# A change to a kernel

A Trainium2 kernel in Tile. Each change is traced through the code before it is run; then its result is given, and at the end why.

## The inputs

From the reference program:

~~~python
D_MODEL = 1024
BATCH = 1
SEQ = 1024
DEPTH = 1
DEC_BATCH = 8
DEC_SEQ = 4
PAST_LEN = 4096
PAGE_SIZE = 128
ATTN_WIDTH = D_MODEL // 2
HEAD_DIM = 64
N_HEADS = ATTN_WIDTH // HEAD_DIM
N_KV_HEADS = 2
GROUP = N_HEADS // N_KV_HEADS
KV_WIDTH = N_KV_HEADS * HEAD_DIM
WINDOW = 128
POOL_WIDTH = D_MODEL - ATTN_WIDTH
POOL_WINDOWS = (2, 4, 8, 16)
N_POOL_GROUPS = len(POOL_WINDOWS)
POOL_GROUP_WIDTH = POOL_WIDTH // N_POOL_GROUPS
POOL_STATE = max(POOL_WINDOWS) - 1
IN_WIDTH = ATTN_WIDTH + 2 * KV_WIDTH + POOL_WIDTH
MIX_WIDTH = ATTN_WIDTH + POOL_WIDTH
D_FF = ((8 * D_MODEL + 3 * 256 - 1) // (3 * 256)) * 256
PLE_DIM = 256
EPS = 1e-6
kernel_name = "hymba_pool_swa_sink_decoder_step"
_drawn_inputs = setup_inputs
def setup_inputs(seed: int = 0) -> dict:
    key = jax.random.key(seed)
    ks = jax.random.split(key, 24)
    f32 = jnp.float32
    def nrm(k, shape, scale):
        return jax.random.normal(k, shape, f32) * scale
    def gain(k, shape):
        return 1.0 + 0.1 * jax.random.normal(k, shape, f32)
    return {
        "x_prompt": nrm(ks[0], (BATCH, SEQ, D_MODEL), 1.0),
        "x_sample": nrm(ks[1], (DEC_BATCH, DEC_SEQ, D_MODEL), 1.0),
        "p_prompt": nrm(ks[2], (DEPTH, BATCH, SEQ, PLE_DIM), 1.0),
        "p_sample": nrm(ks[3], (DEPTH, DEC_BATCH, DEC_SEQ, PLE_DIM), 1.0),
        "cache_k": nrm(ks[4], (DEPTH, DEC_BATCH, WINDOW, N_KV_HEADS, HEAD_DIM), 1.0),
        "cache_v": nrm(ks[5], (DEPTH, DEC_BATCH, WINDOW, N_KV_HEADS, HEAD_DIM), 1.0),
        "state_pool": nrm(ks[6], (DEPTH, DEC_BATCH, POOL_STATE, POOL_WIDTH), 1.0),
        "norm_mix_pre": gain(ks[7], (DEPTH, D_MODEL)),
        "norm_mix_post": gain(ks[8], (DEPTH, D_MODEL)),
        "norm_ffn_pre": gain(ks[9], (DEPTH, D_MODEL)),
        "norm_ffn_post": gain(ks[10], (DEPTH, D_MODEL)),
        "w_in": nrm(ks[11], (DEPTH, D_MODEL, IN_WIDTH), D_MODEL ** -0.5),
        "w_out": nrm(ks[12], (DEPTH, MIX_WIDTH, D_MODEL), MIX_WIDTH ** -0.5),
        "attn_sinks": nrm(ks[13], (DEPTH, N_HEADS), 0.5),
        "w_pool": nrm(ks[14], (DEPTH, N_POOL_GROUPS, POOL_GROUP_WIDTH, POOL_GROUP_WIDTH), POOL_GROUP_WIDTH ** -0.5),
        "pool_scale": gain(ks[15], (DEPTH, POOL_WIDTH)),
        "w_gate": nrm(ks[16], (DEPTH, D_MODEL, D_FF), D_MODEL ** -0.5),
        "w_up": nrm(ks[17], (DEPTH, D_MODEL, D_FF), D_MODEL ** -0.5),
        "w_down": nrm(ks[18], (DEPTH, D_FF, D_MODEL), D_FF ** -0.5),
        "w_ple": nrm(ks[19], (DEPTH, PLE_DIM, D_MODEL), PLE_DIM ** -0.5),
        "w_ple_gate": nrm(ks[20], (DEPTH, D_MODEL, D_MODEL), D_MODEL ** -0.5),
    }
def setup_inputs(seed=0):
    import zlib
    import numpy as np
    out = dict(_drawn_inputs(seed))
    spreads = {}
    factors = {'attn_sinks': 8.0}
    for name, (base, spread) in spreads.items():
        noise = np.random.default_rng([zlib.crc32(name.encode()), seed]).standard_normal(out[name].shape)
        drawn = base * np.exp(spread * noise) if base else spread * noise
        out[name] = __import__('jax').numpy.asarray(drawn.astype(out[name].dtype))
    for name, factor in factors.items():
        out[name] = (out[name] * factor).astype(out[name].dtype)
    return out
~~~

## The kernel

This version passes the check below. Parts that the changes do not touch are left out, as marked.

~~~python
from contextlib import ExitStack
import numpy as np
import concourse.bass as bass
import concourse.tile as tile
from concourse import mybir
from concourse._compat import with_exitstack
from concourse.masks import make_identity
F32 = mybir.dt.float32
F32R = mybir.dt.float32r
AF = mybir.ActivationFunctionType
ALU = mybir.AluOpType
AX = mybir.AxisListType
P = 128
D = 1024
KC = D // P
SEQ = 1024
NDEC, DSEQ = 8, 4
T = SEQ + NDEC * DSEQ
G = 3
N = T // G
NS = (N,) * G
OFF = tuple(N * g for g in range(G + 1))
NX = N
TB = 3
WIN = 128
NB = SEQ // WIN
PW = (2, 4, 8, 16)
PST = 15
FFC = 22
SLAB = 2
NSLAB = FFC // SLAB
AHEAD = 5
LOOK = 4
PLE = 256
EPS = 1e-6
NEG = -1.0e30
UPRE = 16
UEXT = PST + DSEQ
ULEN = UPRE + SEQ + NDEC * UEXT
W_PAIRS = 4
W_RAW = 3
WARM = 8
A_SLOTS = 28
# ... lines 44 to 75 left out
):
    nc = tc.nc
    te, ve, se, ge = nc.tensor, nc.vector, nc.scalar, nc.gpsimd
    cpool = ctx.enter_context(tc.tile_pool(name="cpool", bufs=1))
    wpool = ctx.enter_context(tc.tile_pool(name="wpool", bufs=1))
    apool = ctx.enter_context(tc.tile_pool(name="apool", bufs=1))
    spool = ctx.enter_context(tc.tile_pool(name="spool", bufs=2))
    psum = ctx.enter_context(tc.tile_pool(name="psum", bufs=8, space=bass.MemoryType.PSUM))
    dpool = ctx.enter_context(tc.tile_pool(name="dpool", bufs=1, space=bass.MemoryType.DRAM))
    cnt = [0]
    def nm(s):
        cnt[0] += 1
        return f"{s}{cnt[0]}"
    def act_tile(shape, dt=F32, s="a"):
        return apool.tile(shape, dt, tag="a", bufs=A_SLOTS, name=nm(s))
    def half(g, dt=F32, s="h"):
        return act_tile([P, 4, NS[g]], dt, s)
    pinned = [False]
    def mt(out, src):
        ins = te.transpose(out, src, ident)
        if pinned[0]:
            tc.keep_in_program_order(ins)
    def mm(*args, **kw):
        ins = te.matmul(*args, **kw)
        if pinned[0]:
            tc.keep_in_program_order(ins)
    def bank():
        return psum.tile([P, 512], F32, tag="b", name=nm("b"))
    def tmp(n, s="t", dt=F32):
        return spool.tile([P, n], dt, tag="tmp", bufs=5, name=nm(s), padded_shape=[P, NX])
    def kept(s):
        return spool.tile([P, N], F32, tag="hk", bufs=4, name=nm(s))
    def const(shape, src=None, s="c", dt=F32):
        t = cpool.tile(shape, dt, name=nm(s))
        if src is not None:
            nc.scalar.dma_start(t, src)
        return t
    gn = const([P, 4, KC], gains)
    psc, skp, skd = const([P, 4]), const([P, 8]), const([P, 2])
    ident = const([P, P])
    make_identity(nc, ident)
    ones = const([P, P])
    ge.memset(ones, 1.0)
    ones_r = const([P, P], dt=F32R)
    ge.tensor_copy(ones_r, ones)
    epst = const([P, 1])
    ge.memset(epst, EPS)
    plan = []
    fixed = [False]
    def fix(ins):
        if fixed[0]:
            tc.keep_in_program_order(ins)
    def split(hi, lo, src):
        fix(se.copy(hi, src))
        fix(ve.tensor_tensor(lo, src, hi.bitcast(F32), op=ALU.subtract))
    raws, pairs = {}, {}
    def w_load(j, home=None):
        if j >= len(plan) or j in raws:
            return
        src, shape = plan[j]
        t = home(shape) if home else wpool.tile(shape, F32, tag="wr", bufs=W_RAW, name=nm("wr"))
        nc.sync.dma_start(t, src)
        raws[j] = t
    def w_tile(shape, s):
        return wpool.tile(shape, F32R, tag="wp", bufs=2 * W_PAIRS, name=nm(s))
    def w_split(j, home=None):
        if j >= len(plan) or j in pairs:
            return
        w_load(j)
        shape = plan[j][1]
        hi, lo = (home(shape, F32R) if home else w_tile(shape, s) for s in ("wh", "wl"))
        split(hi, lo, raws[j])
        pairs[j] = (hi, lo)
    def weights(j, ahead=W_PAIRS - 1):
        for i in range(j, j + ahead + 1):
            w_split(i)
            w_load(i + 1)
        return pairs[j]
    def add_plan(src, shape):
        plan.append((src, shape))
        return len(plan) - 1
    U0 = [add_plan(w_in[6 + c], [P, KC, P]) for c in range(4)]
    WK = add_plan(w_in[0], [P, KC, P])
    WV = add_plan(w_in[1], [P, KC, P])
    WQ = [add_plan(w_in[2 + c], [P, KC, P]) for c in range(4)]
    WOP = [add_plan(w_out_a[1, j], [P, 4, 256]) for j in range(2)]
    WOA, WO = [], []
    for _ in range(2):
        WOA.append([add_plan(w_out_a[0, j], [P, 4, 256]) for j in range(2)])
        WO.append([None] * 4 + [add_plan(w_out_b[m], [P, KC, P]) for m in range(4)])
    FIRST2 = tuple(range(NSLAB - 2 * AHEAD, NSLAB, 2))
    WALK = [(s, (2,)) for s in FIRST2]
    WALK += [(s, (0, 1) if s in FIRST2 else (0, 1, 2)) for s in range(NSLAB)]
    LAST2 = len(WALK) - 1
    ITEMS = []
    def item(kind, *js):
        ITEMS.append((kind, js))
        return len(ITEMS) - 1
    def direct_item(src, shape):
        return item("direct", add_plan(src, shape))
    WGU, WD = [], []
    def down_at(n, i):
        if not n or 2 not in WALK[n - 1][1]:
            return ()
        if 2 in WALK[n][1]:
            return () if i else (0, 1)
        return (i,)
    for n, (s, gs) in enumerate(WALK):
# ... lines 184 to 198 left out
    SETS = [list(range(i, min(i + 2, NSLAB))) for i in range(0, NSLAB, 2)]
    QUARTER = {"P1": "11", "P2": "12", "P4": "22"}
    FIVE, TWO = ("P1", "P4", "P2", "S3", "S2"), ("S1", "S4")
    OPERAND = {"P1": "B11", "P2": "B21", "P4": "T4", "S2": "T2", "S3": "T3", "S1": "T1", "S4": "B22"}
    STEPS = [(k, (0, 1)) for k in FIVE + TWO]
    STEPS += [(k, at) for at in ((2, 3), (4, 5)) for k in FIVE]
    STEPS += [(k, (2, 3, 4, 5)) for k in TWO]
    SUMS_AT = ["P2", "P2"] + ["P4"] * 4
    WDN = {}
    for k, at in STEPS:
        for e in at:
            WDN[k, e] = item("quarter" if k in QUARTER else "dsum", k, e, at if e == at[-1] else ())
    WPE = [[], []]
    def plan_ple(n, m):
        wp = direct_item(w_ple[m // 4], [P, 2, 512]) if m % 4 == 0 else WPE[n][-1][0]
        WPE[n].append((wp, direct_item(w_pg[m], [P, KC, P])))
    for m in range(KC):
        plan_ple(0, m)
    PAIRS = ((1, 0), (3, 2), (5, 4), (7, 6))
    W1 = {a: WPE[0][a] if a == KC - 1 else None for a, _ in PAIRS}
    wp1 = WPE[0][-1][0]
    wp0 = None
    for a in (5, 3, 1):
        if a == 3:
            wp0 = item("home", add_plan(w_ple[0], [P, 2, 512]))
        W1[a] = (wp0 if a < 4 else wp1), direct_item(w_pg[a], [P, KC, P])
    RAW2 = {}
    for a, b in PAIRS:
        ja = ITEMS[W1[a][1]][1][0] if a == 1 else add_plan(w_pg[a], [P, KC, P])
        RAW2[a] = ja, add_plan(w_pg[b], [P, KC, P])
    HALF = {1: item("half", RAW2[1][1])}
    W2 = {}
    for a, _ in PAIRS:
        if a < KC - 1:
            HALF[a + 2] = item("half", RAW2[a + 2][1])
        W2[a] = HALF[a], item("sums", *RAW2[a])
    made = {}
    until = [len(ITEMS)]
    quarters = {}
    def q_load(q, e):
        if (q, e) not in quarters:
            n = len(SETS[e])
            shape = [P, n, 512]
            if q == "11" and e > 1:
                t = wpool.tile(shape, F32, tag="wr", bufs=W_RAW, name=nm("wq"))
            else:
                t = act_tile(shape, s="wq")
            s0 = SETS[e][0]
            row, col = int(q[1]) - 1, int(q[0]) - 1
            nc.sync.dma_start(t, w_dn[s0 : s0 + n, col, :, row, :].rearrange("s p n -> p s n"))
            quarters[q, e] = t
        return quarters[q, e]
    def q_loads(kind, js):
        for q in {"P1": ("11",), "P4": ("22", "21"), "P2": ("12",)}.get(js[0], ()):
            q_load(q, js[1])
    def q_split(t):
        hl = w_tile(t.shape, "qh"), w_tile(t.shape, "ql")
        split(*hl, t)
        return hl
    def q_sum(k, e):
        out, a, b, op = {
            "S1": ("22", "21", "22", ALU.add),
            "S3": ("21", "11", "21", ALU.subtract),
            "S2": ("11", "22", "11", ALU.subtract),
            "S4": ("12", "12", "11", ALU.subtract),
        }[k]
        for i in range(len(SETS[e])):
            ge.tensor_tensor(*(q_load(q, e)[:, i, :] for q in (out, a, b)), op=op)
    def need(k, ahead=LOOK):
        for i in range(len(made), max(k + 1, min(k + ahead + 1, until[0]))):
            kind, js = ITEMS[i]
            if kind in ("direct", "home"):
                w_split(js[0], act_tile if kind == "home" else None)
                made[i] = pairs[js[0]]
            elif kind == "half":
                w_load(js[0])
                t = w_tile([P, KC, P], "w2")
                made[i] = t[:, 0:4, :], t[:, 4:8, :]
                split(*made[i], raws[js[0]][:, 4:8, :])
            elif kind == "quarter":
                made[i] = q_split(q_load(QUARTER[js[0]], js[1]))
                if js[0] == SUMS_AT[js[1]]:
                    for n in ("S1", "S3", "S2"):
                        for e in js[2]:
                            q_sum(n, e)
                if js[0] == "P2":
                    for e in js[2]:
                        q_sum("S4", e)
            elif kind == "dsum":
                out = {"S1": "22", "S3": "21", "S2": "11", "S4": "12"}[js[0]]
                made[i] = q_split(q_load(out, js[1]))
            else:
                for j in js:
                    w_load(j)
                made[i] = w_sums(*(raws[j] for j in js))
            for kind, js in ITEMS[i + 1 : i + 3]:
                if kind not in ("quarter", "dsum"):
                    for j in js:
                        w_load(j)
            for kind, js in ITEMS[i + 1 : i + 7]:
                if kind in ("quarter", "dsum"):
                    q_loads(kind, js)
        return made[k]
    def gemm(ps, ops, start=True, stop=True, onto=False):
        last = len(ops) - 1
        kw = dict(skip_group_check=True) if onto else {}
        start = start and not onto
        for i, (wh, wl, xh, xl) in enumerate(ops):
            mm(ps, wh, xh, start=start and i == 0, stop=False, **kw)
            mm(ps, wh, xl, start=False, stop=False, **kw)
            mm(ps, wl, xh, start=False, stop=stop and i == last, **kw)
    def ops8(w, xs):
        wh, wl = w
        return [
            (wh[:, k, :], wl[:, k, :], xs[k // 4][0][:, k % 4, :], xs[k // 4][1][:, k % 4, :])
            for k in range(KC)
        ]
    ordered = [True]
    def order(ins):
        if ordered[0]:
            tc.keep_in_program_order(ins)
    def rstd_steps(acc, wait=14, even=False):
        n = acc.shape[1]
        at = (0, P, n - P)
        sm = bank()
        for i, lo in enumerate(at + at[2:] * even):
            mm(sm[:, i : i + 1], acc[:, lo : lo + P], ones[:, 0:1], start=True, stop=True)
        sd = spool.tile([P, TB], F32, tag="sd", name=nm("sd"))
        se.activation(sd, sm[:, :TB], AF.Sqrt, bias=epst, scale=1.0 / D)
        ve.reciprocal(sd, sd)
        hl = spool.tile([P, 2, TB], F32R, tag="hl", name=nm("hl"))
        ve.tensor_copy(hl[:, 0], sd)
        ve.tensor_tensor(hl[:, 1], sd, hl[:, 0].bitcast(F32), op=ALU.subtract)
        dg = spool.tile([P, 2, 3 * P], F32R, tag="dg", name=nm("dg"))[:, :, :n]
# ... lines 333 to 339 left out
        )
        dg2 = lambda: ve.tensor_tensor(
            dg[:, :, 2 * P :],
            ident[:, P - rest :].unsqueeze(1).to_broadcast([P, 2, rest]),
# ... lines 344 to 349 left out
        ps = bank()
        for h in range(2):
            mm(ps[:, :n], ones_r, dg[:, h], start=h == 0, stop=h == 1)
        return ps[:, :n]
    def acc_tile(g):
        return spool.tile([P, NS[g]], F32, tag=f"acc{g}", bufs=1, name=nm("acc"))
    def sum_halves(sqs, g):
        a, b = sqs
        add = ve.tensor_tensor(a, a, b, op=ALU.add)
        if g == 1:
            order(add)
        ve.tensor_tensor(a[:, 0:2, :], a[:, 0:2, :], a[:, 2:4, :], op=ALU.add)
        acc = acc_tile(g)
        ve.tensor_tensor(acc, a[:, 0, :], a[:, 1, :], op=ALU.add)
        return acc
    def bc4(r):
        return r.unsqueeze(1).to_broadcast([P, 4, r.shape[1]])
    def load(dst, src, by=None):
        tc.keep_in_program_order((by or nc.sync).dma_start(dst, src))
    warm = bank()
    for _ in range(WARM):
        te.matmul(warm[:, :P], ones, ones, start=True, stop=True)
    xr = {}
    def x_load(g, h, parts=(4,)):
        xr[g, h] = half(g, s="xr")
        c = 0
        for n in parts:
            load(xr[g, h][:, c : c + n, :], x[:, 4 * h + c : 4 * h + c + n, OFF[g] : OFF[g + 1]])
            c += n
    xs, acc1, r1 = [[None] * 2 for _ in range(G)], [None] * G, [None] * G
    def x_operand(g, h, behind=False, cs=range(4)):
        t = xr[g, h]
        hi, lo = xs[g][h] = xs[g][h] or (half(g, F32R), half(g, F32R))
        for c in cs:
            gc = gn[:, 0, 4 * h + c : 4 * h + c + 1]
            fix(se.activation(hi[:, c, :], t[:, c, :], AF.Identity, scale=gc))
            ins = ve.scalar_tensor_tensor(
                lo[:, c, :], t[:, c, :], gc, hi[:, c, :].bitcast(F32), op0=ALU.mult, op1=ALU.subtract
            )
            (order if behind else fix)(ins)
    def x_squares(g):
        sqs = [xr[g, h] for h in range(2)]
        for t in sqs:
            fix(se.activation(t, t, AF.Square))
        acc1[g] = sum_halves(sqs, g)
    def u_load(c, h, by=None):
        j = U0[c]
        if h == 0:
            shape = plan[j][1]
            raws[j] = act_tile(shape) if c == 3 else wpool.tile(shape, F32, tag="wr", bufs=W_RAW, name=nm("wr"))
        load(raws[j][:, 4 * h : 4 * h + 4, :], plan[j][0][:, 4 * h : 4 * h + 4, :], by)
    def u_split(c, h):
        j = U0[c]
        if h == 0:
            pairs[j] = w_tile(plan[j][1], "wh"), w_tile(plan[j][1], "wl")
        split(*(t[:, 4 * h : 4 * h + 4, :] for t in pairs[j]), raws[j][:, 4 * h : 4 * h + 4, :])
    u_load(0, 0, nc.scalar)
    tc.keep_in_program_order(se.activation(const([P, 1]), epst, AF.Sqrt))
    x_load(0, 0, (1, 1, 2))
    for c in range(1, 4):
        u_load(c, 0)
    x_load(0, 1)
    for c in range(2):
        u_load(c, 1)
    x_load(1, 0)
    for c in range(2, 4):
        u_load(c, 1)
    x_load(1, 1)
    fixed[0] = True
    x_operand(0, 0, cs=range(1))
    u_split(0, 0)
    x_operand(0, 0, cs=range(1, 4))
    for c in range(1, 4):
        u_split(c, 0)
    x_operand(0, 1)
    for c in range(2):
        u_split(c, 1)
    x_load(2, 0)
    x_operand(1, 0)
    for c in range(2, 4):
        u_split(c, 1)
    x_squares(0)
    fixed[0] = False
    x_operand(1, 1)
    x_load(2, 1)
    for dst, src in ((psc, pscale), (skp, sink_p), (skd, sink_d)):
        load(dst, src)
    wpl = wpool.tile([P, 4, P], F32, tag="wr", bufs=W_RAW, name="wpl")
    nc.sync.dma_start(wpl, w_pool)
    mixp, mixa = [None] * G, [None] * G
    def mix_tiles(g):
        return half(g, F32R, "mh"), half(g, F32R, "ml")
# ... lines 442 to 450 left out
    def toks(a, g):
        lo, hi = UPRE + OFF[g], UPRE + min(SEQ, OFF[g + 1])
        parts = [(a[:, lo:hi], slice(0, hi - lo))]
        if hi - lo < NS[g]:
            d = a[:, UPRE + SEQ : ULEN].rearrange("p (b t) -> p b t", t=UEXT)
            parts.append((d[:, :, PST:], slice(hi - lo, NS[g])))
        return parts
    def like(a, v):
        return a.rearrange("p (b t) -> p b t", t=DSEQ) if len(v.shape) == 3 else a
# ... lines 460 to 464 left out
    def u_decode(c):
        return us[c][:, UPRE + SEQ : ULEN].rearrange("p (b t) -> p b t", t=UEXT)
    def u_prod(c, g, h):
        if h == 0:
            ups[c, g] = bank()
        ps = ups[c, g][:, : NS[g]]
        wh, wl = pairs[U0[c]]
        xh, xl = xs[g][h]
        for k in range(4):
            mm(ps, wh[:, 4 * h + k, :], xh[:, k, :], start=h == 0 and k == 0, stop=False)
            mm(ps, wh[:, 4 * h + k, :], xl[:, k, :], start=False, stop=False)
        for k in range(4):
            mm(ps, wl[:, 4 * h + k, :], xh[:, k, :], start=False, stop=h == 1 and k == 3)
    def u_evict(c, g):
        for v, cols in toks(us[c], g):
            ve.tensor_tensor(v, like(ups[c, g][:, cols], v), like(r1[g][:, cols], v), op=ALU.mult)
    def u_norm(steps, g):
        try:
            next(steps)
        except StopIteration as e:
            se.copy(acc1[g], e.value)
            r1[g] = acc1[g]
# ... lines 487 to 494 left out
    x_operand(2, 0, behind=True)
# ... lines 496 to 547 left out
    def u_mix(c):
        for g in range(G):
            ps = bank()
            hi, lo = mixp[g][0][:, c, :], mixp[g][1][:, c, :]
            gemm(ps[:, : NS[g]], [(wplh[:, c, :], wpll[:, c, :], hi, lo)])
            gc = psc[:, c : c + 1]
            se.activation(hi, ps[:, : NS[g]], AF.Identity, scale=gc)
            ve.scalar_tensor_tensor(lo, ps[:, : NS[g]], gc, hi.bitcast(F32), op0=ALU.mult, op1=ALU.subtract)
# ... lines 556 to 562 left out
        dst = qkv[i]
# ... lines 564 to 575 left out
    QS = P + DSEQ
# ... lines 577 to 603 left out
        at = lo_tok
# ... lines 605 to 615 left out
    def softmax(t, nh, scale, sk, nsk):
        mx = spool.tile([P, nh], F32, tag="mx", name=nm("mx"))
        ve.tensor_reduce(mx, t, axis=AX.X, op=ALU.max)
        nmx = spool.tile([P, nh], F32, tag="nmx", name=nm("nmx"))
        ve.scalar_tensor_tensor(nmx, mx, -scale, nsk, op0=ALU.mult, op1=ALU.min)
        es = spool.tile([P, nh], F32, tag="es", name=nm("es"))
        ve.tensor_tensor(es, sk, nmx, op=ALU.add)
        se.activation(es, es, AF.Exp)
        sm = spool.tile([P, nh], F32, tag="sm", name=nm("sm"))
# ... lines 625 to 628 left out
        ve.tensor_tensor(sm, sm, es, op=ALU.add)
# ... lines 630 to 632 left out
    def m4(i, n=4):
        return am[:, i, :].unsqueeze(1).to_broadcast([P, n, WIN])
    def v4(a):
        return a.rearrange("p (c k) -> p c k", k=WIN)
# ... lines 637 to 639 left out
        first = (b - w + 1) * WIN
# ... lines 641 to 666 left out
    def turned(b, t):
# ... lines 668 to 679 left out
        return ptx, pty
    def values(b, parts):
        ptx, pty = parts
        heads = [(slice(64 * kv, 64 * kv + 64), slice(4 * kv, 4 * kv + 4)) for kv in range(2)]
        if not b:
            o = bank()
            for cols, hs in heads:
                mm(o[cols, :], vtok[:, b, cols], ptx[:, hs, :], start=True, stop=True)
            put(o, 0, WIN)
            return
        os2 = [bank() for _ in range(2)]
        halves = [slice(0, 64), slice(64, P)]
        for cols, hs in heads:
            for o, qs in zip(os2, halves):
                mm(o[cols, :256], vmix[:, b, cols], ptx[:, hs, qs], start=True, stop=False)
        for kv, (cols, hs) in enumerate(heads):
            for i in range(2):
                lo = (i + kv) % 2
                qs = halves[lo]
                mm(os2[lo][cols, :256], vtok[qs, b - 1 + lo, cols], pty[qs, hs, qs], start=False, stop=True)
        for o, qs in zip(os2, halves):
            put(o, b * WIN + qs.start, 64)
    ckt = act_tile([P, NDEC, WIN])
    cvt = act_tile([P, NDEC, P])
    NK = WIN + NDEC * DSEQ
# ... lines 705 to 708 left out
    def dscores():
        t = act_tile([P, 2, NK])
        kvs = [(kv, slice(64 * kv, 64 * kv + 64), bank()) for kv in range(2)]
        for b in range(NDEC):
            for _, rows, ps in kvs:
                mm(ps[:, :WIN], qm[rows, b * P : (b + 1) * P], ckt[rows, b, :], start=b == 0, stop=b == NDEC - 1)
        for _, rows, ps in kvs:
            mm(ps[:, WIN:NK], qd[rows], kT[rows, SEQ:], start=True, stop=True)
        for kv, _, ps in kvs:
            ve.tensor_tensor(t[:, kv, :], ps[:, :NK], dmt[:, kv, :], op=ALU.add)
        softmax(t, 2, 0.125, skd, nskd)
        return t
    def dturned(t):
        pt = act_tile([P, 4, P])
        ps = bank()
        for kv in range(2):
            mt(ps[:, kv * P : (kv + 1) * P], t[:, kv, :WIN])
            mt(ps[: NDEC * DSEQ, (2 + kv) * P : (3 + kv) * P], t[:, kv, WIN:])
        two = ps.rearrange("p (k r) -> p k r", r=P)
        ve.tensor_copy(pt[:, 0:2, :], two[:, 0:2, :])
        ve.tensor_copy(pt[: NDEC * DSEQ, 2:4, :], two[: NDEC * DSEQ, 2:4, :])
        return pt
    def dvalues(pt, o):
# ... lines 732 to 735 left out
        for b in range(NDEC):
            for kv, cols in enumerate(heads):
                mm(
                    by_b(o[cols, :P])[:, :, b, :],
                    cvt[:, b, cols],
                    by_b(pt[:, kv, :])[:, :, b, :],
                    start=False,
                    stop=b == NDEC - 1,
                )
    def out_pool(m, g):
        wh, wl = weights(WOP[m // 2], 1)
        cols = slice((m % 2) * P, (m % 2 + 1) * P)
        ps = bank()
        hi, lo = mixp[g]
        gemm(ps[:, : NS[g]], [(wh[:, k, cols], wl[:, k, cols], hi[:, k, :], lo[:, k, :]) for k in range(4)])
        se.copy(ys[g][0][:, m, :], ps[:, : NS[g]])
    acc = [acc_tile(g) for g in range(G)]
    def squares_into(acc_g, src, first, pin=lambda ins: ins):
        if first:
            pin(se.activation(acc_g, src, AF.Square))
        else:
            sq = tmp(src.shape[-1], "sq")
            pin(se.activation(sq, src, AF.Square))
            pin(ve.tensor_tensor(acc_g, acc_g, sq, op=ALU.add))
    def out_attn(m, g):
        wh, wl = weights(WOA[g != 2][m // 2], 1)
        cols = slice((m % 2) * P, (m % 2 + 1) * P)
        ps = bank()
        hi, lo = mixa[g]
        gemm(ps[:, : NS[g]], [(wh[:, k, cols], wl[:, k, cols], hi[:, k, :], lo[:, k, :]) for k in range(4)])
        yv = ys[g][0][:, m, :]
        ve.tensor_tensor(yv, yv, ps[:, : NS[g]], op=ALU.add)
        squares_into(acc[g], yv, m == 0)
        se.activation(yv, yv, AF.Identity, scale=gn[:, 1, m : m + 1])
    def out_proj(m, g):
        w = weights(WO[g != 2][m], 0)
        ps = bank()
        if ys[g][1] is None:
            ys[g][1] = half(g, s="y")
        gemm(ps[:, : NS[g]], ops8(w, [mixa[g], mixp[g]]))
        se.activation(ys[g][1][:, m - 4, :], ps[:, : NS[g]], AF.Identity, scale=gn[:, 1, m : m + 1])
        squares_into(acc[g], ps[:, : NS[g]], False)
    fill = [(out_pool, m, g) for m in range(4) for g in (2, 0, 1)]
    fill += [(out_attn, m, 2) for m in range(4)] + [(out_proj, m, 2) for m in range(4, KC)]
    def filler(n):
        for _ in range(n):
            if fill:
                f, *at = fill.pop(0)
                f(*at)
# ... lines 785 to 801 left out
        parts = turned(a, t)
# ... lines 803 to 818 left out
    x1d = [[dpool.tile([P, 4, NS[g]], F32, name=nm("x1d")) for _ in range(2)] for g in range(G)]
# ... lines 820 to 823 left out
    def turn(n):
        now[0] += n
        for ch in [ch for ch in chains if ch[2]] or list(chains):
            while ch in chains and ch[1] <= now[0]:
                try:
                    load, wait = next(ch[0])
                except StopIteration:
                    chains.remove(ch)
                    break
                dve[0] = max(dve[0], now[0]) + load / share[0]
                ch[1] = dve[0] + wait
    def chain(steps, wait=0, alone=False):
        chains.append([steps, now[0] + wait, alone])
    def finish(ch_list):
        for ch in ch_list:
            for _ in ch[0]:
                pass
            chains.remove(ch)
# ... lines 842 to 874 left out
    def f_operand(src, g):
        hi, lo = half(g, F32R, "fh"), half(g, F32R, "fl")
        split(hi, lo, src)
        return hi, lo
    f7 = {}
    def t_sum(name):
        (b11, b21), (b12, b22) = ys[0], ys[1]
        out, a, b = {
            "T1": (b11, b12, b11),
            "T3": (b12, b22, b12),
            "T2": (b22, b22, b11),
            "T4": (b21, b21, b22),
        }[name]
        ve.tensor_tensor(out, a, b, op=ALU.subtract)
        f7[name] = f_operand(out, 0)
    pinned[0] = True
    chain(ffn_steps(2), 16, alone=True)
# ... lines 892 to 910 left out
    spilled = {}
    def hid_put(slot, ht):
        split(new_hid[0][:, slot, :], new_hid[0][:, SLAB + slot, :], ht)
    def stage(key, pair, src):
        e = next(i for i, ps in enumerate(SETS) if pair in ps)
        i = SETS[e].index(pair)
        if (key, e) not in staged:
            staged[key, e] = act_tile([P, 2, 2, N], F32R, "st")
        t = staged[key, e]
        split(t[:, 0, i, :], t[:, 1, i, :], src)
        if i == len(SETS[e]) - 1:
            spilled[key, e] = dpool.tile([P, 2, 2, N], F32, name=nm("xd"))
            if e < len(SETS) - 1:
                spill(key, e)
    def spill(key, e):
        n = len(SETS[e])
        nc.sync.dma_start(spilled[key, e][:, :, :n], staged[key, e][:, :, :n].bitcast(F32))
    evens = []
    def pair_put(pair, slot, h0, h1):
        def sub(out, a, b):
            ve.tensor_tensor(out, a, b, op=ALU.subtract)
        if slot == 0:
            stage("B11", pair, h0)
            sub(h0, h1, h0)
            stage("T1", pair, h0)
            evens[:] = h0, h1
            return
        t1, b12 = evens
        stage("B21", pair, h0)
        stage("B22", pair, h1)
        sub(t1, h1, t1)
        stage("T2", pair, t1)
        sub(h0, h0, t1)
        stage("T4", pair, h0)
        sub(b12, h1, b12)
        stage("T3", pair, b12)
    def w_sums(a1, a2):
        a11, a12, a21, a22 = a1[:, 0:4, :], a1[:, 4:8, :], a2[:, 0:4, :], a2[:, 4:8, :]
# ... lines 949 to 956 left out
        for src in (a1, a2):
            hl = w_tile([P, KC, P], "sh"), w_tile([P, KC, P], "sl")
            split(*hl, src)
            two.append(hl)
        (s24, s31) = two
        return {"S2": quarter(s24, 0), "S4": quarter(s24, 1), "S3": quarter(s31, 0), "S1": quarter(s31, 1)}
    def ops4(w, x):
        return [(w[0][:, k, :], w[1][:, k, :], x[0][:, k, :], x[1][:, k, :]) for k in range(4)]
    def quarter(w, h):
        return tuple(t[:, 4 * h : 4 * h + 4, :] for t in w)
    SUMS = [p[2] for ps in WGU for p in ps if p[2] is not None]
    until[0] = SUMS[0]
    def gate_up(items, pair, slot, gs, pending):
        ig, iu, is_ = items
        n = N
        def product(w, x, onto=None):
            ps = bank() if onto is None else onto
            gemm(ps[:, :n], ops4(w, x), onto=onto is not None)
            turn(12)
            return ps
        def direct(w):
            ps = bank()
            gemm(ps[:, :n], ops8(w, fs[2]))
            turn(24)
            return ps[:, :n]
        def add(out, a, ps):
            ve.tensor_tensor(out, a, ps[:, :n], op=ALU.add)
        wg = need(ig)
        if 0 in gs:
            p1 = tmp(n, "p1")
            ps1 = product(quarter(wg, 0), f7["B11"])
            se.copy(p1, ps1[:, :n])
            until[0] = next((a for a in SUMS if a > is_), len(ITEMS))
        if 2 in gs:
            sl = tmp(n, "sl")
            se.activation(sl, direct(wg), AF.Silu)
        elif 0 in gs:
            p4 = product(quarter(need(iu), 1), f7["T4"])
        if 0 in gs:
            c11 = tmp(n, "c11")
            se.activation(c11, product(quarter(wg, 1), f7["B21"], ps1)[:, :n], AF.Silu)
            pending()
        wu = need(iu)
        if 2 in gs:
            ve.tensor_tensor(sl, sl, direct(wu), op=ALU.mult)
            if slot == 0:
                new_hid[0] = half(2, F32R, "hid")
            hid_put(slot, sl)
        if 0 not in gs:
            pending()
            return
        if 2 in gs:
            p4 = product(quarter(wu, 1), f7["T4"])
        s = need(is_)
        add(p1, p1, product(s["S2"], f7["T2"]))
        u3 = kept("u3")
        add(u3, p1, product(s["S3"], f7["T3"]))
        c21 = kept("c21")
        add(c21, u3, p4)
        ve.tensor_tensor(c21, c21, c11, op=ALU.mult)
        p5 = product(s["S1"], f7["T1"])
        add(u3, u3, p5)
        add(p1, p1, p5)
        add(p1, p1, product(s["S4"], f7["B22"]))
        se.activation(p1, p1, AF.Silu)
        ve.tensor_tensor(u3, u3, p1, op=ALU.mult)
        pair_put(pair, slot, c21, u3)
    os_ = [None] * G
    def down(n, m):
        wh, wl = need(WD[n][m // 4])
        cols = slice((m % 4) * P, (m % 4 + 1) * P)
        ps = bank()
        v = ps[:, : NS[2]]
        h = hid[0]
        gemm(v, [(wh[:, k, cols], wl[:, k, cols], h[:, k, :], h[:, SLAB + k, :]) for k in range(SLAB)])
        turn(6)
        if os_[2] is None:
            os_[2] = [half(2, s="o") for h in range(2)]
        o = os_[2][m // 4][:, m % 4, :]
        if m not in begun:
            begun.add(m)
            se.copy(o, v)
        else:
            ve.tensor_tensor(o, o, v, op=ALU.add)
    begun = set()
    x2 = [[None] * 2 for _ in range(G)]
    x2s = [None] * G
    pls = [None] * G
    acc3 = [None] * G
    def finished(m, g, *pin):
        first = acc3[g] is None
        if first:
            acc3[g] = acc_tile(g)
        o = os_[g][m // 4][:, m % 4, :]
        squares_into(acc3[g], o, first, *pin)
        se.activation(o, o, AF.Identity, scale=gn[:, 3, m : m + 1])
    sums7 = {}
    xops = {}
    def x_get(n):
        if n < len(STEPS):
            k, at = STEPS[n]
            for e in at:
                key = OPERAND[k]
                if (key, e) not in xops:
                    w = len(SETS[e])
                    t = act_tile([P, 2, 2, N], F32R, "xo")
                    nc.sync.dma_start(t[:, :, :w].bitcast(F32), spilled[key, e][:, :, :w])
                    xops[key, e] = t
    def down7(n):
        k, at = STEPS[n]
        final = n >= len(STEPS) - len(FIVE + TWO)
        for i in range(n, n + 2):
            x_get(i)
        if k not in sums7:
            sums7[k] = half(0, s="u")
            if len(sums7) == len(FIVE + TWO):
                os_[0] = [sums7["P2"], sums7["P4"]]
                os_[1] = [sums7["P1"], sums7["S3"]]
        banks = [bank() for _ in range(4)] if len(at) > 2 else [None] * 4
        def part(j, e):
            wh, wl = need(WDN[k, e], 2)
            x = xops[OPERAND[k], e]
            cols = slice(j * P, (j + 1) * P)
            ops = [(wh[:, i, cols], wl[:, i, cols], x[:, 0, i, :], x[:, 1, i, :]) for i in range(len(SETS[e]))]
            gemm(banks[j][:, :N], ops, e == at[0], e == at[-1])
            turn(3 * len(ops))
        if len(at) > 2:
            for e in at[:-1]:
                for j in range(4):
                    part(j, e)
        for j in range(4):
            if len(at) > 2:
                part(j, at[-1])
            else:
                banks[j] = bank()
                for e in at:
                    part(j, e)
            v = banks[j][:, :N]
            u = {q: t[:, j, :] for q, t in sums7.items()}
            def add(out, a, b):
                ve.tensor_tensor(out, a, b, op=ALU.add)
            if n < len(FIVE + TWO):
                se.copy(u[k], v)
                continue
            add(u[k], u[k], v)
            if not final:
                continue
            if k == "P2":
                add(u["P2"], u["P1"], u["P2"])
                finished(j, 0)
            elif k == "S2":
                add(u["P1"], u["P1"], u["S2"])
                add(u["S3"], u["S3"], u["P1"])
                add(u["P4"], u["P4"], u["S3"])
                finished(4 + j, 0)
            elif k == "S1":
                add(u["S3"], u["S3"], u["S1"])
                add(u["P1"], u["P1"], u["S1"])
                finished(4 + j, 1)
            elif k == "S4":
                add(u["P1"], u["P1"], u["S4"])
                finished(j, 1)
    e7 = {}
    def e_sum(name):
        (b11, b21), (b12, b22) = x2[0], x2[1]
        (t1, t3), (t2, t4) = os_[0], os_[1]
        out, a, b = {
            "T1": (t1, b12, b11),
            "T3": (t3, b22, b12),
            "T2": (t2, b22, t1),
            "T4": (t4, b21, t2),
        }[name]
        ve.tensor_tensor(out, a, b, op=ALU.subtract)
        e7[name] = f_operand(out, 0)
    def ple_steps(g):
        pl = half(g, F32R, "pl")
        pls[g] = pl[:, 0:2, :], pl[:, 2:4, :]
        for k in range(2):
            pr = tmp(NS[g], "pr")
            nc.sync.dma_start(pr, p[:, k, OFF[g] : OFF[g + 1]])
            split(pl[:, k, :], pl[:, 2 + k, :], pr)
        x2s[g] = []
        for h in range(2):
            x2[g][h] = half(g, s="x2")
            nc.sync.dma_start(x2[g][h], x1d[g][h])
        r = yield from rstd_steps(acc3[g], 28)
        for h in range(2):
            yh, xh = os_[g][h], x2[g][h]
            ve.tensor_tensor(yh, yh, bc4(r), op=ALU.mult)
            ve.tensor_tensor(xh, xh, yh, op=ALU.add)
            yield 20, 0
            if g == 2:
                x2s[g].append(f_operand(xh, g))
            elif (g, h) != (1, 0):
                e7[f"B{h + 1}{g + 1}"] = f_operand(xh, g)
            yield 10, 0
        if g == 1:
            for name in ("T1", "T2", "T3", "T4"):
                e_sum(name)
                yield 20, 0
    def downs(n, halves):
        hid[:] = old_hid
        for h in halves:
            for m in range(4 * h, 4 * h + 4):
                down(n, m)
    for n, (s, gs) in enumerate(WALK):
        if n == AHEAD:
            finish(list(chains))
        old_hid = list(new_hid)
        for i in range(SLAB):
            if n == len(WALK) - 1:
                x_get(i)
            gate_up(WGU[n][i], s, i, gs, lambda: downs(n - 1, down_at(n, i)))
    old_hid = list(new_hid)
    downs(LAST2, (0, 1))
    for k in OPERAND.values():
        spill(k, len(SETS) - 1)
    share[0] = 0.3
    for n in range(len(STEPS) - 2):
        down7(n)
        for m in {3: range(3), 4: range(3, KC)}.get(n, ()):
            finished(m, 2, tc.keep_in_program_order)
        if n == 4:
            chain(ple_steps(2), 30)
    finish(list(chains))
    early = {}
    def embed(wp, m, g):
        ph, pl = pls[g]
        wh, wl = need(wp)
        cols = slice((m % 4) * P, (m % 4 + 1) * P)
        pp = bank()
        gemm(pp[:, :N], [(wh[:, k, cols], wl[:, k, cols], ph[:, k, :], pl[:, k, :]) for k in range(2)])
        turn(6)
        return pp[:, :N]
    def embed_early(wp, m, g, tiles=[None, None]):
        if m % 4 == 0:
            tiles[m // 4] = half(g, s="pp")
        v = tiles[m // 4][:, m % 4, :]
        se.copy(v, embed(wp, m, g))
        early[m, g] = v
    def ple_end(gate, wp, m, g, parts=1, into=None):
        pp = early.pop((m, g)) if (m, g) in early else embed(wp, m, g)
        xm = x2[g][m // 4][:, m % 4, :]
# ... lines 1200 to 1211 left out
    def ple_out(m, g):
        wp, w = WPE[0][m]
        need(wp)
        pg = bank()
        gemm(pg[:, :N], ops8(need(w), x2s[g]))
        turn(24)
        ple_end(pg[:, :N], wp, m, g)
    def product(w, x):
        ps = bank()
        gemm(ps[:, :N], ops4(w, x))
        turn(12)
        return ps[:, :N]
    p1s = []
    def ple_first(a):
        wp, w = W1[a]
        need(wp)
        wg = need(w)
        if not p1s:
            p1s.append(half(0, s="p1"))
        ps = bank()
        gemm(ps[:, :N], ops4(quarter(wg, 0), e7["B11"]))
        turn(12)
        se.copy(p1s[0][:, a // 2, :], ps[:, :N])
        yield
        gemm(ps[:, :N], ops4(quarter(wg, 1), e7["B21"]), onto=True)
        turn(12)
        ple_end(ps[:, :N], wp, a, 0)
    def ple_rest(a, b):
        w, js = W2[a]
        p1 = p1s[0][:, a // 2, :]
        def add(out, x, ps):
            ve.tensor_tensor(out, x, ps, op=ALU.add)
        a22 = need(w)
        p4 = product(a22, e7["T4"])
        s = need(js)
        add(p1, p1, product(s["S2"], e7["T2"]))
        early_s4 = b < KC - 2
        if early_s4:
            s4 = product(s["S4"], e7["B22"])
        u3 = tmp(N, "u3")
        add(u3, p1, product(s["S3"], e7["T3"]))
        if early_s4:
            add(p1, p1, s4)
        c21 = tmp(N, "c21")
        add(c21, u3, p4)
        ple_end(c21, None, b, 0)
        p5 = product(s["S1"], e7["T1"])
        add(u3, u3, p5)
        add(p1, p1, p5)
        ple_end(u3, None, b, 1)
        if early_s4:
            ple_end(p1, None, a, 1)
        else:
            ple_end(product(s["S4"], e7["B22"]), None, a, 1, parts=2, into=p1)
    chain(ple_steps(0), 84)
    down7(len(STEPS) - 2)
    down7(len(STEPS) - 1)
    share[0] = 0.7
    chain(ple_steps(1), 56)
    for m in range(KC):
        ple_out(m, 2)
        embed_early(WPE[0][m][0], m, 0)
    finish(chains[:-1])
    until[0] = W2[1][1]
    firsts = [ple_first(a) for a in (7, 5, 3, 1)]
    def embeds(wp, ms):
        for m in ms:
            embed_early(wp, m, 1)
    next(firsts[0])
    next(firsts[1])
    list(firsts[0])
    embeds(W1[7][0], range(4, KC))
    next(firsts[2])
    list(firsts[1])
    next(firsts[3])
    list(firsts[2])
    until[0] = len(ITEMS)
    for a, _ in PAIRS[1:]:
        for j in RAW2[a]:
            w_load(j, act_tile if j != RAW2[3][1] else None)
    embeds(W1[1][0], range(4))
    list(firsts[3])
    finish(list(chains))
    for a, b in PAIRS:
        ple_rest(a, b)
_OUTS = [
    ("y", (P, KC, T)),
    ("kp", (P, WIN)),
    ("vp", (P, P)),
# ... lines 1301 to 1314 left out
    tiles = lambda w: w.reshape(w.shape[0] // P, P, w.shape[1] // P, P).transpose(2, 1, 0, 3)
# ... lines 1316 to 1334 left out
        "w_pg": tiles(i["w_ple_gate"][0]),
# ... lines 1336 to 1348 left out
def kernel(**inputs):
# ... lines 1350 to 1353 left out
    for name, a in _layout(inputs).items():
        arrays[f"in_{name}_dram"] = a
        args.append(nc.dram_tensor(f"in_{name}_dram", a.shape, mybir.dt.from_np(a.dtype), kind="ExternalInput").ap())
    for name, shape in _OUTS:
        args.append(nc.dram_tensor(f"out_{name}_dram", shape, F32, kind="ExternalOutput").ap())
# ... lines 1359 to 1375 left out
~~~

## The check

Each version is built for the chip and then run in the instruction-level simulator with its race detector on. The run must end, and the outputs must be finite and agree with the reference within bounds. A version can fail by a data race, a semaphore race, a deadlock, NaN or inf, wrong values, a read of memory that it has not written, or a refusal by the build. The simulator fills memory that was never written with NaN and refuses most reads of bytes that still belong to an earlier tile. Tile gives a tile its slot at its first write; tiles of one tag take their slots in the order in which the code first writes them, while other ready work may be reordered; a deadlock over slots is found when the kernel is built.

## Change 1, to the kernel above

~~~diff
--- before.py
+++ after.py
@@ -129,11 +129,12 @@
         fix(se.copy(hi, src))
         fix(ve.tensor_tensor(lo, src, hi.bitcast(F32), op=ALU.subtract))
     raws, pairs = {}, {}
-    def w_load(j, home=None):
+    in_a = set()
+    def w_load(j):
         if j >= len(plan) or j in raws:
             return
         src, shape = plan[j]
-        t = home(shape) if home else wpool.tile(shape, F32, tag="wr", bufs=W_RAW, name=nm("wr"))
+        t = act_tile(shape) if j in in_a else wpool.tile(shape, F32, tag="wr", bufs=W_RAW, name=nm("wr"))
         nc.sync.dma_start(t, src)
         raws[j] = t
     def w_tile(shape, s):
@@ -214,7 +215,7 @@
         WPE[n].append((wp, direct_item(w_pg[m], [P, KC, P])))
     for m in range(KC):
         plan_ple(0, m)
-    PAIRS = ((1, 0), (3, 2), (5, 4), (7, 6))
+    PAIRS = ((7, 6), (1, 0), (3, 2), (5, 4))
     W1 = {a: WPE[0][a] if a == KC - 1 else None for a, _ in PAIRS}
     wp1 = WPE[0][-1][0]
     wp0 = None
@@ -224,14 +225,19 @@
         W1[a] = (wp0 if a < 4 else wp1), direct_item(w_pg[a], [P, KC, P])
     RAW2 = {}
     for a, b in PAIRS:
-        ja = ITEMS[W1[a][1]][1][0] if a == 1 else add_plan(w_pg[a], [P, KC, P])
-        RAW2[a] = ja, add_plan(w_pg[b], [P, KC, P])
-    HALF = {1: item("half", RAW2[1][1])}
+        if a == KC - 1:
+            RAW2[a] = tuple(ITEMS[WPE[0][m][1]][1][0] for m in (a, b))
+        else:
+            ja = ITEMS[W1[a][1]][1][0] if a == 1 else add_plan(w_pg[a], [P, KC, P])
+            RAW2[a] = ja, add_plan(w_pg[b], [P, KC, P])
+    HALF = {KC - 1: WPE[0][KC - 2][1]}
     W2 = {}
-    for a, _ in PAIRS:
-        if a < KC - 1:
-            HALF[a + 2] = item("half", RAW2[a + 2][1])
+    for (a, _), (nxt, _) in zip(PAIRS, PAIRS[1:] + PAIRS[:1]):
+        if nxt < KC - 1:
+            HALF[nxt] = item("half", RAW2[nxt][1])
         W2[a] = HALF[a], item("sums", *RAW2[a])
+    in_a.update(ITEMS[W1[a][1]][1][0] for a in (3, 1))
+    in_a.update(j for a in (3, 5) for j in RAW2[a])
     made = {}
     until = [len(ITEMS)]
     quarters = {}
@@ -353,59 +359,60 @@
         return ps[:, :n]
     def acc_tile(g):
         return spool.tile([P, NS[g]], F32, tag=f"acc{g}", bufs=1, name=nm("acc"))
-    def sum_halves(sqs, g):
+    def sum_halves(sqs, g, pin=lambda ins: ins):
         a, b = sqs
-        add = ve.tensor_tensor(a, a, b, op=ALU.add)
+        add = pin(ve.tensor_tensor(a, a, b, op=ALU.add))
         if g == 1:
             order(add)
-        ve.tensor_tensor(a[:, 0:2, :], a[:, 0:2, :], a[:, 2:4, :], op=ALU.add)
+        pin(ve.tensor_tensor(a[:, 0:2, :], a[:, 0:2, :], a[:, 2:4, :], op=ALU.add))
         acc = acc_tile(g)
-        ve.tensor_tensor(acc, a[:, 0, :], a[:, 1, :], op=ALU.add)
+        pin(ve.tensor_tensor(acc, a[:, 0, :], a[:, 1, :], op=ALU.add))
         return acc
     def bc4(r):
         return r.unsqueeze(1).to_broadcast([P, 4, r.shape[1]])
-    def load(dst, src, by=None):
-        tc.keep_in_program_order((by or nc.sync).dma_start(dst, src))
+    def load(dst, src):
+        tc.keep_in_program_order(nc.sync.dma_start(dst, src))
+    tc.keep_in_program_order(se.activation(const([P, 1]), epst, AF.Sqrt))
     warm = bank()
     for _ in range(WARM):
         te.matmul(warm[:, :P], ones, ones, start=True, stop=True)
     xr = {}
-    def x_load(g, h, parts=(4,)):
+    def x_load(g, h, n=1):
         xr[g, h] = half(g, s="xr")
-        c = 0
-        for n in parts:
-            load(xr[g, h][:, c : c + n, :], x[:, 4 * h + c : 4 * h + c + n, OFF[g] : OFF[g + 1]])
-            c += n
+        for c in range(0, 4, 4 // n):
+            cs = slice(c, c + 4 // n)
+            k = slice(4 * h + c, 4 * h + c + 4 // n)
+            load(xr[g, h][:, cs, :], x[:, k, OFF[g] : OFF[g + 1]])
     xs, acc1, r1 = [[None] * 2 for _ in range(G)], [None] * G, [None] * G
-    def x_operand(g, h, behind=False, cs=range(4)):
+    def x_operand(g, h, behind=False):
         t = xr[g, h]
-        hi, lo = xs[g][h] = xs[g][h] or (half(g, F32R), half(g, F32R))
-        for c in cs:
+        hi, lo = half(g, F32R), half(g, F32R)
+        for c in range(4):
             gc = gn[:, 0, 4 * h + c : 4 * h + c + 1]
             fix(se.activation(hi[:, c, :], t[:, c, :], AF.Identity, scale=gc))
             ins = ve.scalar_tensor_tensor(
                 lo[:, c, :], t[:, c, :], gc, hi[:, c, :].bitcast(F32), op0=ALU.mult, op1=ALU.subtract
             )
             (order if behind else fix)(ins)
+        xs[g][h] = hi, lo
     def x_squares(g):
         sqs = [xr[g, h] for h in range(2)]
         for t in sqs:
             fix(se.activation(t, t, AF.Square))
         acc1[g] = sum_halves(sqs, g)
-    def u_load(c, h, by=None):
+    def u_load(c, h):
         j = U0[c]
         if h == 0:
             shape = plan[j][1]
             raws[j] = act_tile(shape) if c == 3 else wpool.tile(shape, F32, tag="wr", bufs=W_RAW, name=nm("wr"))
-        load(raws[j][:, 4 * h : 4 * h + 4, :], plan[j][0][:, 4 * h : 4 * h + 4, :], by)
+        load(raws[j][:, 4 * h : 4 * h + 4, :], plan[j][0][:, 4 * h : 4 * h + 4, :])
     def u_split(c, h):
         j = U0[c]
         if h == 0:
             pairs[j] = w_tile(plan[j][1], "wh"), w_tile(plan[j][1], "wl")
         split(*(t[:, 4 * h : 4 * h + 4, :] for t in pairs[j]), raws[j][:, 4 * h : 4 * h + 4, :])
-    u_load(0, 0, nc.scalar)
-    tc.keep_in_program_order(se.activation(const([P, 1]), epst, AF.Sqrt))
-    x_load(0, 0, (1, 1, 2))
+    u_load(0, 0)
+    x_load(0, 0, 2)
     for c in range(1, 4):
         u_load(c, 0)
     x_load(0, 1)
@@ -416,9 +423,8 @@
         u_load(c, 1)
     x_load(1, 1)
     fixed[0] = True
-    x_operand(0, 0, cs=range(1))
     u_split(0, 0)
-    x_operand(0, 0, cs=range(1, 4))
+    x_operand(0, 0)
     for c in range(1, 4):
         u_split(c, 0)
     x_operand(0, 1)
@@ -750,13 +756,13 @@
         gemm(ps[:, : NS[g]], [(wh[:, k, cols], wl[:, k, cols], hi[:, k, :], lo[:, k, :]) for k in range(4)])
         se.copy(ys[g][0][:, m, :], ps[:, : NS[g]])
     acc = [acc_tile(g) for g in range(G)]
-    def squares_into(acc_g, src, first, pin=lambda ins: ins):
+    def squares_into(acc_g, src, first):
         if first:
-            pin(se.activation(acc_g, src, AF.Square))
+            se.activation(acc_g, src, AF.Square)
         else:
             sq = tmp(src.shape[-1], "sq")
-            pin(se.activation(sq, src, AF.Square))
-            pin(ve.tensor_tensor(acc_g, acc_g, sq, op=ALU.add))
+            se.activation(sq, src, AF.Square)
+            ve.tensor_tensor(acc_g, acc_g, sq, op=ALU.add)
     def out_attn(m, g):
         wh, wl = weights(WOA[g != 2][m // 2], 1)
         cols = slice((m % 2) * P, (m % 2 + 1) * P)
@@ -966,7 +972,7 @@
         return tuple(t[:, 4 * h : 4 * h + 4, :] for t in w)
     SUMS = [p[2] for ps in WGU for p in ps if p[2] is not None]
     until[0] = SUMS[0]
-    def gate_up(items, pair, slot, gs, pending):
+    def gate_up(items, pair, slot, gs, pending, late=None):
         ig, iu, is_ = items
         n = N
         def product(w, x, onto=None):
@@ -1020,7 +1026,10 @@
         add(p1, p1, product(s["S4"], f7["B22"]))
         se.activation(p1, p1, AF.Silu)
         ve.tensor_tensor(u3, u3, p1, op=ALU.mult)
-        pair_put(pair, slot, c21, u3)
+        if late is None:
+            pair_put(pair, slot, c21, u3)
+        else:
+            late.append((pair, slot, c21, u3))
     os_ = [None] * G
     def down(n, m):
         wh, wl = need(WD[n][m // 4])
@@ -1043,12 +1052,20 @@
     x2s = [None] * G
     pls = [None] * G
     acc3 = [None] * G
-    def finished(m, g, *pin):
+    def finished_all(g):
+        sqs = [half(g, s="sq") for _ in range(2)]
+        for sq, o in zip(sqs, os_[g]):
+            tc.keep_in_program_order(se.activation(sq, o, AF.Square))
+        acc3[g] = sum_halves(sqs, g, tc.keep_in_program_order)
+        for m in range(KC):
+            o = os_[g][m // 4][:, m % 4, :]
+            se.activation(o, o, AF.Identity, scale=gn[:, 3, m : m + 1])
+    def finished(m, g):
         first = acc3[g] is None
         if first:
             acc3[g] = acc_tile(g)
         o = os_[g][m // 4][:, m % 4, :]
-        squares_into(acc3[g], o, first, *pin)
+        squares_into(acc3[g], o, first)
         se.activation(o, o, AF.Identity, scale=gn[:, 3, m : m + 1])
     sums7 = {}
     xops = {}
@@ -1159,6 +1176,7 @@
         for h in halves:
             for m in range(4 * h, 4 * h + 4):
                 down(n, m)
+    late = []
     for n, (s, gs) in enumerate(WALK):
         if n == AHEAD:
             finish(list(chains))
@@ -1166,18 +1184,19 @@
         for i in range(SLAB):
             if n == len(WALK) - 1:
                 x_get(i)
-            gate_up(WGU[n][i], s, i, gs, lambda: downs(n - 1, down_at(n, i)))
+            last = late if (n, i) == (LAST2, SLAB - 1) else None
+            gate_up(WGU[n][i], s, i, gs, lambda: downs(n - 1, down_at(n, i)), last)
     old_hid = list(new_hid)
     downs(LAST2, (0, 1))
+    pair_put(*late[0])
     for k in OPERAND.values():
         spill(k, len(SETS) - 1)
     share[0] = 0.3
     for n in range(len(STEPS) - 2):
         down7(n)
-        for m in {3: range(3), 4: range(3, KC)}.get(n, ()):
-            finished(m, 2, tc.keep_in_program_order)
-        if n == 4:
-            chain(ple_steps(2), 30)
+        if n == 2:
+            finished_all(2)
+            chain(ple_steps(2), 40)
     finish(list(chains))
     early = {}
     def embed(wp, m, g):
@@ -1242,10 +1261,12 @@
         def add(out, x, ps):
             ve.tensor_tensor(out, x, ps, op=ALU.add)
         a22 = need(w)
+        if a == KC - 1:
+            a22 = quarter(a22, 1)
         p4 = product(a22, e7["T4"])
         s = need(js)
         add(p1, p1, product(s["S2"], e7["T2"]))
-        early_s4 = b < KC - 2
+        early_s4 = (a, b) != PAIRS[-1]
         if early_s4:
             s4 = product(s["S4"], e7["B22"])
         u3 = tmp(N, "u3")
@@ -1272,7 +1293,7 @@
         ple_out(m, 2)
         embed_early(WPE[0][m][0], m, 0)
     finish(chains[:-1])
-    until[0] = W2[1][1]
+    until[0] = W2[7][1]
     firsts = [ple_first(a) for a in (7, 5, 3, 1)]
     def embeds(wp, ms):
         for m in ms:
@@ -1286,9 +1307,9 @@
     next(firsts[3])
     list(firsts[2])
     until[0] = len(ITEMS)
-    for a, _ in PAIRS[1:]:
+    for a, _ in PAIRS[2:]:
         for j in RAW2[a]:
-            w_load(j, act_tile if j != RAW2[3][1] else None)
+            w_load(j)
     embeds(W1[1][0], range(4))
     list(firsts[3])
     finish(list(chains))
~~~

### Trace

1. Hunks in order.
- `w_load`: tag `a` for j in `in_a`, else tag `wr` (3 slots).
- `PAIRS` starts with (7,6).
- `RAW2[7]` reuses the raws of `WPE[0][7]` and `WPE[0][6]`; `HALF[7]` is item `WPE[0][6][1]`; `in_a` is filled.
- `sum_halves` gains `pin`; `load`, `x_operand`, `u_load` lose arguments and `x_load` takes `n` in place of `parts`; the Sqrt moves up; the first loads change.
- `u_split(0, 0)` precedes `x_operand(0, 0)`.
- `squares_into` loses `pin`.
- `gate_up` gains `late` and can defer `pair_put` (tags `hk`, `a`).
- `finished_all`: two `sq` tiles in `a`, tag `acc2`.
- `late = []`; the last `pair_put` follows `downs(LAST2, ...)`; `ple_steps(2)` is chained at n=2.
- `ple_rest`: `quarter(a22, 1)` for a=7; `early_s4` is false for (5,4).
- `until[0] = W2[7][1]`; explicit loads for `PAIRS[2:]`.

The lines left out of `w_sums`, `ple_end` and `rstd_steps` are not guessed at.

2. Start-up. `x_load(0, 0, 2)` runs c=0,2 with `cs` 0:2 and 2:4; n=1 gives 0:4. All four chunks are written before `x_operand` reads them. The Sqrt reads `epst`, which `ge.memset(epst, EPS)` wrote earlier. The printed callers match the new signatures.

3. Is `late[0]` filled? FIRST2 = 1,3,5,7,9, so s=10 has gs (0,1,2) and reaches `late.append`. `hk` holds the two `evens` plus `c21` and `u3`, 4 of 4 slots, and `down` takes no `kept` tile. `SETS[5]=[10]`, so `stage` creates `spilled[key, 5]` inside `pair_put`, which precedes the `spill` loop. Tag `a` then holds os 2, xo 4, quarters at most 8, st 7, hid 1: 22 of 28.

4. `finished_all(2)`. `os_[2]` is complete after `downs(LAST2, (0, 1))`. The Squares write both `sq` tiles whole and read `o` before the in-place scaling, a tracked WAR. `order(add)` runs only for g==1, so the value `pin` returns is unused. The three adds sum 8 chunks, as `finished` did. At n=2 tag `a` holds quarters 8, sums 3, xo 4, os 2, sq 2: 19. At n=4: quarters 8, sums 5, xo 4, os 2, pl and x2 3: 22. At n=5: 8+6+4+2+3 = 23, plus four `x2s` tiles is 27, under 28.

5. Item numbers of the PLE phase, relative: 0 ple0, 1-4 pg0-3, 5 ple1, 6-9 pg4-7, 10 pg5', 11 home, 12 pg3', 13 pg1', 14 half1, 15 sums7, 16 half3, 17 sums1, 18 half5, 19 sums3, 20 sums5. Each half precedes the sums item that shares its raw (14<17, 16<19, 18<20). The splits of items 8 and 9 precede 15. `quarter(a22, 1)` gives `[:, 4:8, :]` of pg6's hi and lo, the same content a "half" item holds. `RAW2[7]` is ordered (a, b) like the others.

6. Can `wr` deadlock? The raws of pg6 and pg7 stay until item 15, which leaves one slot.
- pg5' takes it once pg5's raw is split.
- home takes it once pg5' is split.
- `RAW2[1][1]` takes it once home is split, and holds it to item 17.

pg3', pg1', `RAW2[3]` and `RAW2[5]` are in `in_a`, so no fourth `wr` tile is asked for. Item 15 needs only the two raws already resident.

7. Can `wp` (8 slots) deadlock?
- ple1, pg5, pg6, pg7 fill it. pg5' gets pg5's slots after the gemm of `ple_out(5, 2)`.
- `next(firsts[0])` and `next(firsts[1])` use pg7 and pg5', both resident.
- `list(firsts[0])` frees pg7, which pg3' takes.
- `embeds(W1[7][0], ...)` frees ple1, since `ple_end` pops `early[7,0]` and `early[5,0]` without `embed`; pg1' takes it.
- `list(firsts[1])` frees pg5'; half1 takes one slot.
- sums7 wants 4 while pg6 2, pg1' 2 and half1 1 are held, so 3 are free. `list(firsts[3])` frees pg1' without reading sums7, and the `p4` product frees pg6.
- Then half1, half3 and sums7 hold 6. sums1's first pair fits, and its second pair follows the S2 and early S4 products of (7,6).
- The last pair needs no successor slots, so the late S4 is harmless.

Each slot is released by a matmul that precedes its taker's first reader.

8. Does first-write order in `a` close a cycle? Home's hi and lo are written in code at `need(w)` of m=5 and depend, through steps 6 and 7, on the gemm of `ple_out(5, 2)`. That gemm reads `x2s[2]`, pg5 and a bank, none of them a later `a` tile. The matmuls of m=5..7 need no new `a` tile either, because `pp` is taken at m=4. A shortage there ends when m=7 releases `x2s[2]`, `x2[2]`, pl2 and pl0.

9. The count of `a` after m=7: x2 4, B11/B21 4, os 4, pl1 1, pp 2, home 2, pg3' and pg1' raws 2, B22 2: 21.
- T1 gives 23, T2 24, T3 25; T4 peaks at 27 and settles at 25.
- p1 gives 26, `RAW2[3][1]` (prefetched at item 14) 27.
- After `list(firsts[0])` the pg3' split frees one, 26; `pp` for m=4..7 gives 27.
- `next(firsts[3])` ends B11, 25; three explicit loads give 28.
- The `pp` tile of `embeds(W1[1][0], range(4))` is the 29th. Does it stall for ever? Its four gemms write banks only: 4 banks plus `firsts[3]`'s `ps`, 5 of 8. When they end, home (2) and pl1 are released and the `se.copy` gets its slot.
- If T4 falls between p1 and `list(firsts[0])`, it asks for 29 and waits; the gemm of `list(firsts[0])` needs no `a` tile, frees pg7 and so the pg3' raw. If it falls after the embeds, 26+2 = 28 fits.

10. Values in the reordered tail. `ple_rest(7, 6)` reads `p1s[0][:, 3, :]`, written by `firsts[0]`. It pops `early` (6,0), (6,1), (7,1), all filled by `embed_early`. (5,4) takes the `parts=2` branch with `early[5,1]` present. Every (m, g) is ended once: group 2 in `ple_out`, odd m of group 0 in `ple_first`, the rest in `ple_rest`. No new operand sits in PSUM for GpSimd or DMA; `sq` is fp32 SBUF on ScalarE and VectorE.

11. Weighing. No printed line gives an unwritten read, a wrong index or a refused operand. The riskiest new access is the long hold on the pg6 and pg7 raws and the pg6 pair, together with the 28-slot `a` tag reaching its limit. The two `in_a.update(...)` lines close the `wr` side, and the releases in steps 7 and 9 close the rest. The remaining risk is a slot deadlock from a tile taken in omitted lines. The forecast is a pass.

Verdict before the run: it passes the check (chance of passing: 82 in 100).

### Result

The version passed the check. It also gave the right result on a Trainium2 chip.

## Why change 1 passed

A near version deadlocked:

~~~text
DeadlockException: Deadlock detected!
Tile wr1673_10419 (needed by I-10420, InstDMACopy from kernel.py::137) is waiting for a slot of tag 'wr' of pool 'wpool' (bufs=3); all of that tag's slots are held by wr1617_10113, wr1634_10193, wr1665_10365.
If the tiles on a line above must be live at the same time, raise bufs= for their tag or give some of them another tag.
  line 1379, in kernel: with tile.TileContext(nc) as tc:
~~~

From that version to this one:

~~~diff
--- before.py
+++ after.py
@@ -130,9 +130,10 @@
         fix(ve.tensor_tensor(lo, src, hi.bitcast(F32), op=ALU.subtract))
     raws, pairs = {}, {}
-    def w_load(j, home=None):
+    in_a = set()
+    def w_load(j):
         if j >= len(plan) or j in raws:
             return
         src, shape = plan[j]
-        t = home(shape) if home else wpool.tile(shape, F32, tag="wr", bufs=W_RAW, name=nm("wr"))
+        t = act_tile(shape) if j in in_a else wpool.tile(shape, F32, tag="wr", bufs=W_RAW, name=nm("wr"))
         nc.sync.dma_start(t, src)
         raws[j] = t
@@ -236,4 +237,6 @@
             HALF[nxt] = item("half", RAW2[nxt][1])
         W2[a] = HALF[a], item("sums", *RAW2[a])
+    in_a.update(ITEMS[W1[a][1]][1][0] for a in (3, 1))
+    in_a.update(j for a in (3, 5) for j in RAW2[a])
     made = {}
     until = [len(ITEMS)]
@@ -1292,6 +1295,4 @@
     finish(chains[:-1])
     until[0] = W2[7][1]
-    for a in (3, 1):
-        w_load(ITEMS[W1[a][1]][1][0], act_tile)
     firsts = [ple_first(a) for a in (7, 5, 3, 1)]
     def embeds(wp, ms):
@@ -1309,5 +1310,5 @@
     for a, _ in PAIRS[2:]:
         for j in RAW2[a]:
-            w_load(j, act_tile)
+            w_load(j)
     embeds(W1[1][0], range(4))
     list(firsts[3])
~~~

The weakest place is tag `wr` (`W_RAW = 3`). `RAW2[7]` now reuses the raws of `w_pg[7]` and `w_pg[6]`, so two slots stay held until the "sums" item of (7,6).

The deciding rule comes from the code: `w_load` returns on `j in raws`, so the first call picks the pool. In the near version that call was the prefetch `w_load(j)` in `need`, which reaches the `W1[3]` and `W1[1]` weights at m=4 and m=5 of the `ple_out` loop. The later `w_load(ITEMS[W1[a][1]][1][0], act_tile)` did nothing.

The `W1[1]` raw is also `RAW2[1][0]`, held until the sums of (1,0), so it filled the third slot. `RAW2[1][1]`, loaded at m=6, was the fourth, and no holder can be released first:
- The sums of (1,0) read it.
- The sums of (7,6) write `wp` tiles after `HALF[1]`, which splits it. The check states that tiles of one tag are first written in code order.

The message names no weights. `wr1673_10419` is likely `RAW2[1][1]`, and the holders are likely those three raws.

`in_a.update(ITEMS[W1[a][1]][1][0] for a in (3, 1))` fixes the pool before any call, so that raw goes to tag `a`. In the kernel before the change it sat in `wr` safely, because the `w_pg[6]` and `w_pg[7]` raws were released at their split. The second `in_a.update` line alone: not run.

The trace in hindsight. Step 6 decided it: two `wr` slots held to item 15, the third passed from pg5' to home to `RAW2[1][1]`, and pg1' kept out by `in_a`. That is the slot the near version lost. 

Steps 5, 7 and 10 rested partly on left-out lines of `w_sums` and `ple_end`. Step 2's signature check covered printed callers only. The tag `a` counts in steps 3, 4 and 9 could not include tiles taken in left-out lines.

The build settles the doubt left in step 11: no slot deadlock arises in `wr`, `wp` or `a`. The right result on the chip supports the reordered tail of step 10.

To carry over. When a change makes raw tiles live longer in a tag with few slots, list every holder up to its last reader. If a memoized loader is also called by a look-ahead, find its first call in code order, because that call picks the pool and a later call with another pool is a no-op.
